# A change to a kernel

A Trainium2 kernel in Tile. Each change is traced through the code before it is run; then its result is given, and at the end why.

## The inputs

From the reference program:

~~~python
D_MODEL = 1024
BATCH = 1
SEQ = 256
DEPTH = 1
CHUNK = 64
Q_BLOCK = 128
SSD_INNER = D_MODEL // 2
SSD_HEAD_DIM = 64
SSD_HEADS = SSD_INNER // SSD_HEAD_DIM
SSD_GROUPS = 2
SSD_STATE = 128
SSD_CONV = 4
SSD_BC = SSD_GROUPS * SSD_STATE
XBC_DIM = SSD_INNER + 2 * SSD_BC
MLA_V = 64
MLA_HEADS = (D_MODEL - SSD_INNER) // MLA_V
MLA_NOPE = 64
MLA_ROPE = 32
Q_LORA = 384
KV_LORA = 256
ROPE_BASE = 10000.0
MIX_WIDTH = SSD_INNER + MLA_HEADS * MLA_V
OFF_Z = 0
OFF_XBC = OFF_Z + SSD_INNER
OFF_DT = OFF_XBC + XBC_DIM
OFF_QA = OFF_DT + SSD_HEADS
OFF_KVA = OFF_QA + Q_LORA
OFF_KR = OFF_KVA + KV_LORA
IN_COLS = OFF_KR + MLA_ROPE
N_EXPERTS = 32
TOP_K = 4
D_FF_EXPERT = 1024
SWIGLU_LIMIT = 7.0
SWIGLU_ALPHA = 1.702
MOE_BLOCK = 256
NORM_EPS = 1e-6
MAX_STREAM_OFFSET = 16384
kernel_name = 'hybrid_ssd_mla_moe_stream_block'
~~~

The reference program's inputs, by name, type and shape:

~~~text
x: float32 [1, 256, 1024]
c: float32 [1, 1024]
positions: int32 [1, 256]
w_ada: float32 [1, 1024, 6144]
b_ada: float32 [1, 6144]
pre_mix_norm: float32 [1, 1024]
w_in: float32 [1, 1024, 2216]
conv_w: float32 [1, 4, 1024]
conv_b: float32 [1, 1024]
dt_bias: float32 [1, 8]
a_log: float32 [1, 8]
d_skip: float32 [1, 8]
ssd_norm: float32 [1, 512]
q_a_norm: float32 [1, 384]
w_q_up: float32 [1, 384, 768]
kv_a_norm: float32 [1, 256]
w_kv_up: float32 [1, 256, 1024]
mla_norm: float32 [1, 512]
w_out: float32 [1, 1024, 1024]
post_mix_norm: float32 [1, 1024]
pre_ffn_norm: float32 [1, 1024]
w_router: float32 [1, 1024, 32]
b_router: float32 [1, 32]
w_gate_up: float32 [1, 32, 1024, 2048]
b_gate_up: float32 [1, 32, 2048]
w_down: float32 [1, 32, 1024, 1024]
b_down: float32 [1, 32, 1024]
post_ffn_norm: float32 [1, 1024]
~~~

## The kernel

This version passes the check below. Parts that the changes do not touch are left out, as marked.

~~~python
import math
from contextlib import ExitStack
import numpy as np
import concourse.bass as bass
import concourse.tile as tile
from concourse import mybir
F32 = mybir.dt.float32
F32R = mybir.dt.float32r
BF = mybir.dt.bfloat16
I32 = mybir.dt.int32
U32 = mybir.dt.uint32
AF = mybir.ActivationFunctionType
OP = mybir.AluOpType
AX = mybir.AxisListType
PSUM = bass.MemoryType.PSUM
D = 1024
S = 256
P = 128
TT = S // P
KT = D // P
# ... lines 21 to 23 left out
FF = 1024
FT = FF // P
CAP = 64
OV = 32
EPS = 1e-6
# ... lines 29 to 37 left out
def constants():
    c = np.zeros((P, IDW + CEND), np.float32)
    i = np.arange(P)
    same = (i[:, None] // CHUNK) == (i[None, :] // CHUNK)
# ... lines 42 to 48 left out
    c[:, CIO : CIO + CAP] = 1.0 + np.arange(CAP)[None, :]
# ... lines 50 to 56 left out
RING = 7
PAIRS = (("w0", "w1"), ("w2", "w3"), ("w4", "w5"), ("w6", "x0"), ("f2", "f3"), ("f4", "f5"), ("f0", "f6"), ("f7", "f8"), ("v1", "v3"))
HALF = {t: (i, j) for i, p in enumerate(PAIRS) for j, t in enumerate(p)}
class Stream:
    def __init__(self, alloc, tags):
        self.alloc, self.free, self.todo, self.held = alloc, list(tags), [], {}
        self.idle, self.pairs, self.want_small = {"x0"}, [], 0
    def want(self, name, load, pair=False):
        self.want_small += not pair
        self.todo.append((name, load, pair))
# ... lines 67 to 95 left out
    def done(self, name):
        self.add(self.held.pop(name)[1])
    def add(self, *tags):
        for t in tags:
            if isinstance(t, int):
                self.pairs.append(t)
            elif self.want_small and t[0] == "w":
# ... lines 103 to 106 left out
def body(ctx, tc, a, out, ne=NE):
    nc = tc.nc
    V, A, G, T, SP = nc.vector, nc.scalar, nc.gpsimd, nc.tensor, nc.sync
    sb = ctx.enter_context(tc.tile_pool(name="sb", bufs=1))
    whole = {}
    def tl(shape, name, tag=None, dt=F32):
        tag = tag or name
        if tag not in HALF:
            return sb.tile(shape, dt, tag=tag, name=name)
        i, j = HALF[tag]
        if i not in whole:
            whole[i] = pair(i, "".join(PAIRS[i]))
        return part_of(whole[i], j, shape)
# ... lines 120 to 129 left out
        return sb.tile([P, 4096], F32, tag=f"pair{tag}", name=name) if isinstance(tag, int) else tl([P, 2048], name, tag)
    idf = tl([P, IDW], "ident")
    A.dma_start(idf, a["cst"][:, 0:IDW])
    ident, freq = idf[:, :P], idf[:, P:]
    early = tl([E_END, P], "early")
    SP.dma_start(early[E_C : E_C + 8, :], a["c"].rearrange("b (k q) -> (b k) q", q=P))
    SP.dma_start(early[E_PM : E_PM + 8, :], a["pre_mix_norm"].rearrange("l (k q) -> (l k) q", q=P))
    SP.dma_start(early[E_B1 : E_B1 + 16, :], a["b_ada"][:, 0:2048].rearrange("l (k q) -> (l k) q", q=P))
# ... lines 138 to 140 left out
    x = tl([P, TT, D], "x")
    for t in range(TT):
        SP.dma_start(x[:, t, :], a["x"].rearrange("b (t p) d -> p (b t) d", p=P)[:, t, :])
# ... lines 144 to 151 left out
    wr = v2[:, 1792:2048].rearrange("p (k e) -> p k e", k=KT)
    bgr = tl([P, 4, P], "bgr")
    g1b = tl([P, D], "g1b")
    small = []
    def side(dst, src):
        small.append((dst, src))
    def rows(r, src, n):
        side(prm[r : r + n, :], src.rearrange("l (k q) -> (l k) q", q=P))
# ... lines 160 to 162 left out
    for r, src, n in ((0, a["b_ada"][:, 3072:5120], 8), (8, a["pre_ffn_norm"], 4)):
        side(prm2[r : r + n, :], src.rearrange("l (k q) -> (l k) q", q=2 * P))
# ... lines 165 to 168 left out
    for j, n in enumerate(("dt_bias", "a_log", "d_skip")):
        side(hd[:, j, :], a[n].to_broadcast([P, NH]))
    for j, o in enumerate((2048, 2560, 5120, 5632)):
        side(badd[32 * j : 32 * j + 1, :], a["b_ada"][:, o : o + 512])
    side(brt, a["b_router"].to_broadcast([P, NE]))
    side(wr.rearrange("p (j r) e -> p j (r e)", r=2), a["w_router"].rearrange("l (j p r) e -> p (l j) (r e)", p=P, r=2))
    side(bgr.rearrange("p r q -> p (r q)"), a["b_gate_up"].rearrange("l e (m q) -> (l e m) q", q=4 * P))
    side(g1b, a["post_mix_norm"].to_broadcast([P, D]))
    st_ = Stream(buffer, [f"w{j}" for j in range(RING)])
# ... lines 178 to 183 left out
    w_gu = a["w_gate_up"].rearrange("l e (j p r) c -> (l e) p j (r c)", p=P, r=2)
    w_dn = a["w_down"].rearrange("l e (j p r) c -> (l e) p j r c", p=P, r=4)
    def ld(view, src):
        def f(t):
            SP.dma_start(view(t), src)
        return f
    def want_mod(h, ks):
        for k0 in ks:
            def f(t, k0=k0):
                tv = t.rearrange("p (k s c) -> p k s c", k=2, s=2)
                for s in range(2):
                    SP.dma_start(tv[:, :, s, :], w_adh[:, k0 : k0 + 2, s, h, :])
            st_.want(f"mod{h}{k0}", f)
# ... lines 197 to 204 left out
    def ld_nat(k0):
        def f(t):
            tv = natv(t)
            SP.dma_start(tv[:, :, 0:392], w_in[:, k0 : k0 + 2, 1536:1928])
            SP.dma_start(tv[:, :, 392:424], w_in[:, k0 : k0 + 2, 2184:2216])
            SP.dma_start(tv[:, :, 424:680], w_in[:, k0 : k0 + 2, 1928:2184])
        return f
    def some(n):
        for _ in range(min(n, len(small))):
            dst, src = small.pop(0)
            def f(dst=dst, src=src):
                tc.keep_in_program_order(SP.dma_start(dst, src))
            st_.side(f)
    want_mod(0, (0, 2, 4, 6))
    for q in range(4):
        st_.want(f"xbc{2 * q}", ld(halves, w_in[:, 2 * q : 2 * q + 2, 512:1536]))
        if q < 2:
            want_mod(1, (4 * q,))
        st_.want(f"nat{2 * q}", ld_nat(2 * q))
        if q < 2:
            want_mod(1, (4 * q + 2,))
    some(8)
    for k0 in range(0, KT, 4):
        st_.want(f"z{k0}", ld(zv, w_in[:, k0 : k0 + 4, 0:512]))
    wq1 = v3[:, 0:768]
    side(wq1, w_q[:, 2, :])
    small.insert(0, small.pop())
    st_.want("wq0", ld(qv, w_q[:, 0:2, :]))
    some(4)
    st_.want("wkv", ld(halves, w_kv))
    some(2)
    def want_wo(*ks):
        for k0 in ks:
            st_.want(f"wo{k0}", ld(halves, w_out[:, k0 : k0 + 2, :]))
    for r in (1, 2):
        want_wo(*{2: (4, 6)}.get(r, ()))
        for k in range(KT):
            st_.want(f"ada{r}{k}", ld(lambda t: t, w_ada[:, k, 2048 * r : 2048 * r + 2048]))
            some(1)
# ... lines 244 to 272 stand in the diff
    onesb = tl([P, P], "onesb", dt=BF)
    V.memset(onesb, 1.0)
    epsc = tl([P, 1], "epsc")
    V.memset(epsc, EPS)
    epsw = tl([P, 1], "epsw")
    halfpi = tl([P, 1], "halfpi")
    V.memset(halfpi, math.pi / 2)
    scr = tl([P, 512], "scr", dt=BF)
    prT = tl([P, P], "prT")
    biasT = tl([P, 4 * P], "biasT")
    gate = tl([P, TT, NE], "gate")
    rkp = tl([P, TT, NE], "rkp")
    cnt = tl([1, NE], "cnt", dt=I32)
    md2 = tl([P, 2, KT], "md2")
    def d_of(q):
        return slice(256 * (q // 2) + q % 2, 256 * (q // 2) + 256, 2)
    def col(r):
        return prT[:, r : r + 1]
    def rstd_of(ss, n, width, name, r=None):
        m = tl([P, n], name + "m")
        A.activation(m, ss, AF.Sqrt, bias=epsc, scale=1.0 / width)
# ... lines 294 to 297 left out
    with ExitStack() as fc:
        ps = fc.enter_context(tc.tile_pool(name="ps", bufs=1, space=PSUM))
        turn = {}
        def bank(name, tag="A"):
            return ps.tile([P, 512], F32, tag=tag, name=name, bufs={"A": 4, "B": 2, "Z": 2}[tag])
        def two(shape, name):
            turn[name] = 1 - turn.get(name, 1)
            return tl(shape, name, f"{name}{turn[name]}")
        flip = [0]
        def evac(dst, src, eng=None):
# ... lines 308 to 310 left out
            if eng == "v":
                V.tensor_copy(dst, src)
            else:
                A.copy(dst, src)
        def transpose_rows(src, nk, evac_fn, tag, first=0):
            for k0 in range(first, nk, 2):
                b = bank("tr", tag)
                bv = b.rearrange("p (k t q) -> p k t q", k=2, t=TT)
                n = min(2, nk - k0)
                for k in range(n):
                    for t in range(TT):
                        T.transpose(bv[:, k, t, :], src[:, t, (k0 + k) * P : (k0 + k + 1) * P], ident)
                evac_fn(k0, n, b)
        pt = bank("pt", "B")
        T.transpose(pt[:, :E_END], early, ident[:E_END, :E_END])
        prE = tl([P, E_END], "prE")
        V.tensor_copy(prE, pt[:, :E_END])
        cact = tl([P, KT], "cact")
        A.activation(cact, prE[:, E_C : E_C + KT], AF.Silu)
        crep = v2[:, 1536:1792].rearrange("p (k e) -> p k e", k=KT)
        V.tensor_copy(crep, cact[:, :, None].to_broadcast([P, KT, 32]))
# ... lines 332 to 339 left out
        V.tensor_scalar(kk, kk, MAGIC, None, op0=OP.subtract)
        rest = 2 * math.pi
        for j, bits in enumerate((7, 9, 11, 24)):
            if j < 3:
                q = 2.0 ** (math.floor(math.log2(rest)) - bits + 1)
                cj = math.floor(rest / q) * q
            else:
                cj = float(np.float32(rest))
            rest -= cj
            V.scalar_tensor_tensor(ang, kk, -cj, ang, op0=OP.mult, op1=OP.add)
        V.tensor_scalar(ang, ang, 0.5, None, op0=OP.mult)
# ... lines 351 to 354 left out
        A.activation(ch_, ang, AF.Sin, bias=halfpi, scale=-1.0)
        cos = tl([P, TT, 16], "cos")
        sin = tl([P, TT, 16], "sin")
        V.scalar_tensor_tensor(sin, sh_, 2.0, ch_, op0=OP.mult, op1=OP.mult)
        V.scalar_tensor_tensor(cos, sh_, -2.0, sh_, op0=OP.mult, op1=OP.mult)
        V.tensor_scalar(cos, cos, 1.0, None, op0=OP.add)
        ssx = tl([P, TT], "ssx")
        xn = tl([P, TT, D], "xn", "f0")
        for t in range(TT):
            A.activation(xn[:, t, :], x[:, t, :], AF.Square, accum_out=ssx[:, t : t + 1])
        rx = rstd_of(ssx, TT, D, "rx")
        for t in range(TT):
            A.activation(xn[:, t, :], x[:, t, :], AF.Copy, scale=rx[:, t : t + 1])
        hT = tl([P, KT, S], "hT", "f1")
        hThl = pair(4, "hThl", F32R)
        hTh, hTl = (part_of(hThl, j, [P, KT, S]) for j in range(2))
        transpose_rows(xn, KT, lambda k0, n, b: evac(hT[:, k0 : k0 + n, :].rearrange("p k s -> p (k s)"), b[:, : n * S], "a"), "A")
        def split(w, i, n=2048, eng=V, parts=1, heng=A, own=None):
# ... lines 373 to 375 left out
            for i in range(parts):
                sl = slice(i * n // parts, (i + 1) * n // parts)
                if heng is A:
                    A.copy(hi[:, sl], w[:, sl])
                else:
                    tc.keep_in_program_order(heng.tensor_copy(hi[:, sl], w[:, sl]))
                eng.tensor_tensor(lo[:, sl], w[:, sl], hi[:, sl], op=OP.subtract)
# ... lines 383 to 387 left out
        a1 = tl([P, KT], "a1")
# ... lines 389 to 396 left out
        def mod_sum(h):
            b = bank("mo", "Z")
            for k0 in range(0, KT, 2):
                w = st_.take(f"mod{h}{k0}").rearrange("p (k s c) -> p k s c", k=2, s=2)
                for k in range(2):
                    for s in range(2):
                        o = 64 * k + 32 * s
                        T.matmul(b[o : o + 32, :], crep[:, k0 + k, :], w[:, k, s, :], start=k0 == 0, stop=k0 == KT - 2)
                st_.done(f"mod{h}{k0}")
            sums[h] = two([P, 512], "md")
            A.copy(sums[h], b)
        def mod_use(h):
            for j in range(4):
                T.matmul(mc[:, 8 * h + 2 * j : 8 * h + 2 * j + 2], sums[h][:, j * P : (j + 1) * P], sel, start=h + j == 0, stop=True,
                         skip_group_check=True)
            half = two([P, 2, 4], "mh")
            ksl = slice(4 * h, 4 * h + 4)
# ... lines 414 to 416 left out
            for j in range(4):
                k = 4 * h + j
                A.activation(hTh[:, k, :], hT[:, k, :], AF.Identity, bias=half[:, 0, j : j + 1], scale=a1[:, k : k + 1])
# ... lines 420 to 423 left out
        def split_xbc(q):
            w = [halves(v) for v in split(st_.take(f"xbc{2 * q}"), 5 + q % 2, parts=2)]
            st_.done(f"xbc{2 * q}")
            return w
        def in_xbc(q, w):
            k0 = 2 * q
            for k in (0, 1):
                for ct in range(8):
                    mm3(pa[ct // 2][:, ct % 2, :], [v[:, k, ct * P : (ct + 1) * P] for v in w], (hTh[:, k0 + k, :], hTl[:, k0 + k, :]),
                        k0 + k == 0 and ct % 2 == 0, k0 + k == KT - 1, skip_group_check=True)
        def split_nat(q):
            w = [natv(v) for v in split(st_.take(f"nat{2 * q}"), 7, 1360, eng=G)]
            st_.done(f"nat{2 * q}")
            return w
        def in_nat(q, w):
            k0 = 2 * q
            for k in (0, 1):
                for t in range(TT):
                    h = [v[:, k0 + k, t * P : (t + 1) * P] for v in (hTh, hTl)]
                    mm3(pn[t][:, :424], h, [v[:, k, 0:424] for v in w], k0 + k == 0 and t == 1, k0 + k == KT - 1, skip_group_check=True)
                    mm3(pn[2][:, t * 256 : t * 256 + 256], h, [v[:, k, 424:680] for v in w], k0 + k + t == 0, k0 + k == KT - 1,
                        skip_group_check=True)
# ... lines 446 to 462 left out
        T.transpose(pt[:, :R_END], prm[:R_END, :], ident[:R_END, :R_END])
        for r in range(2):
            T.transpose(pt[:, R_END + 12 * r : R_END + 12 * r + 12], prm2[:, r::2], ident[:12, :12])
# ... lines 466 to 470 left out
        for t in range(TT):
            V.tensor_copy(qkn[:, t, :QL], pn[t][:, 8 : 8 + QL])
            A.copy(qkn[:, t, QL:], pn[2][:, t * 256 : t * 256 + 256])
        ssq = tl([P, 2 * TT], "ssq")
        dtk = tl([P, TT, 40], "dtk")
        for t in range(TT):
            A.activation(scr[:, :QL], qkn[:, t, :QL], AF.Square, accum_out=ssq[:, t : t + 1])
            A.activation(scr[:, :KVL], qkn[:, t, QL:], AF.Square, accum_out=ssq[:, TT + t : TT + t + 1])
            V.tensor_copy(dtk[:, t, 0:8], pn[t][:, 0:8])
            V.tensor_copy(dtk[:, t, 8:40], pn[t][:, 392:424])
        ordered = tc.manual_schedule(engines={mybir.EngineType.PE})
        ordered.__enter__()
        qkT = part_of(qk, 1, [P, 5, S])
        def ev_gain(k0, n, b):
            for k in range(n):
                r = R_QA + k0 + k
                A.activation(qkT[:, k0 + k, :], b[:, k * S : (k + 1) * S], AF.Copy, scale=col(r))
# ... lines 488 to 490 left out
        def gate_in(k0):
            zc = zv(st_.take(f"z{k0 - k0 % 4}"))[:, k0 % 4 : k0 % 4 + 2, :]
# ... lines 493 to 495 left out
            A.copy(zt[:, 0], zc)
            G.tensor_tensor(zt[:, 1], zc, zt[:, 0], op=OP.subtract)
            if k0 % 4 == 2:
                st_.done(f"z{k0 - 2}")
            for k in range(2):
                for t in range(TT):
                    mm3(pz[t], [v[:, k0 + k, t * P : (t + 1) * P] for v in (hTh, hTl)], [zt[:, j, k, :] for j in range(2)], k0 + k == 0, k0 + k == KT - 1)
            if k0 == KT - 2:
# ... lines 504 to 506 left out
        def rope(dst, src, t, n, cos, sin):
            cb = cos[:, t, None, :].to_broadcast([P, n, 16])
            sb_ = sin[:, t, None, :].to_broadcast([P, n, 16])
            ts_ = [two([P, 4, 16], f"ro{m}_")[:, :n, :] for m in range(1, 5)]
# ... lines 511 to 516 left out
        def q_up(t, h):
# ... lines 518 to 522 left out
            bv = b[:, :384].rearrange("p (h c) -> p h c", h=4)
# ... lines 524 to 528 left out
        def kv_up(t, h):
# ... lines 530 to 533 left out
            bv = b.rearrange("p (h c) -> p h c", h=4)
# ... lines 535 to 539 left out
        ms = []
# ... lines 541 to 543 left out
        def weighed(k):
            w = st_.take(f"ada1{k}")
            for h in range(2):
                sl = slice(1024 * h, 1024 * h + 1024)
# ... lines 548 to 555 left out
        def ada(n=1):
            for _ in range(min(n, len(rows_left))):
# ... lines 558 to 560 left out
                done = (r, k) in ((1, 0), (2, KT - 1))
# ... lines 562 to 647 left out
        def qk_tr(h0):
            for src, dst in ((qn, qT), (kn, kT)):
                b = bank("qkt")
                bv = b.rearrange("p (h t q) -> p h t q", h=2, t=TT)
# ... lines 652 to 657 left out
        on = onx[:, 0:1024].rearrange("p (t c) -> p t c", t=TT)
# ... lines 659 to 661 left out
        at, prs = [], {}
        def score(i):
# ... lines 664 to 666 left out
            bv = b.rearrange("p (h k) -> p h k", h=per)
# ... lines 668 to 672 left out
            pr = two([P, 512], "pr")
            for h in range(per):
                A.activation(pr[:, h * kl : (h + 1) * kl], bv[:, h, :], AF.Exp, bias=mx[:, h : h + 1], scale=SCALE,
                             accum_out=den[:, t, h0 + h : h0 + h + 1])
            prs[i] = pr
        def turn_p(i):
            pr, tb = prs[i], at[3]
# ... lines 680 to 721 left out
        bn = tl([P, TT, 256], "bn")
# ... lines 723 to 725 left out
        def xc_tr(ct):
            b = bank("xt", "B")
            bv = b.rearrange("p (t c q) -> p t c q", t=TT, c=2)
# ... lines 729 to 740 left out
        def cb():
            b = bank("cb", "B")
            for t in range(TT):
                for g in range(2):
                    ts_ = slice(t * P, (t + 1) * P)
# ... lines 746 to 748 left out
        def state(c):
# ... lines 750 to 755 left out
            bv = heads(b)
# ... lines 757 to 777 left out
        def decay(t, h0):
            md = (two([P, 512], "md") if t == 0 else onx[:, 1024 + 128 * h0 : 1536 + 128 * h0]).rearrange("p (h l) -> p h l", h=4)
            b = bank("rr", "B")
            bv = b.rearrange("p (h l) -> p h l", h=4)
# ... lines 782 to 800 left out
        def ev_mix(off, r):
            def f(k0, n, b):
                for k in range(n):
                    h, bk = mixh[:, off + k0 + k, :], b[:, k * S : (k + 1) * S]
                    A.activation(h, bk, AF.Copy, scale=col(r + k0 + k))
# ... lines 806 to 808 left out
        def part(k, i, own=None):
            wo[k] = [halves(v) for v in split(st_.take(f"wo{k}"), i, parts=4, eng=G, heng=G if k >= 4 else A, own=own)]
            st_.done(f"wo{k}")
        def proj(t, h, ks):
            for k in ks:
                mm3(pm[2 * t + h], [v[:, k, t * P : (t + 1) * P] for v in (mixh, mixl)],
                    [v[:, k % 2, h * 512 : h * 512 + 512] for v in wo[k - k % 2]], k == 4, k == 3)
        tiles = [(t, h) for t in range(TT) for h in range(2)]
        def spread(dst, r, j):
            for h in range(2):
                b = bank("bc", "Z")
                T.matmul(b, ones[32 * (j + h) : 32 * (j + h) + 1, :], ms[r][32 * (j + h) : 32 * (j + h) + 1, :], start=True, stop=True)
                V.tensor_tensor(dst[:, h * 512 : h * 512 + 512], b, dst[:, h * 512 : h * 512 + 512], op=OP.mult)
        s2, a2 = md2[:, 0, :], md2[:, 1, :]
        wra = tl([P, KT, NE], "wra")
        def columns():
            b2 = prT[:, R_B2 : R_B2 + 16].rearrange("p (r h q) -> p r h q", r=2, h=2)
            for r in range(2):
                b = bank("mt2", "Z")
                for q in range(4):
                    T.transpose(b[:, q * P : (q + 1) * P], ms[r][:, d_of(q)], ident)
                bv = b.rearrange("p (q j m) -> p j q m", q=4, j=4)[:, 2 - 2 * r : 4 - 2 * r, :, 0]
                V.tensor_tensor(md2[:, r, :].rearrange("p (h q) -> p h q", h=2), bv, b2[:, r], op=OP.add)
            V.scalar_tensor_tensor(a2, a2, 1.0, prT[:, R_PF : R_PF + KT], op0=OP.add, op1=OP.mult)
            V.tensor_tensor(wra, wr, a2[:, :, None].to_broadcast([P, KT, NE]), op=OP.mult)
        def shift_logits():
            sw = tl([P, KT, NE], "sw", "prm")
            V.tensor_tensor(sw, wr, s2[:, :, None].to_broadcast([P, KT, NE]), op=OP.mult)
# ... lines 837 to 839 left out
            T.matmul(b[:, :NE], ones, sr, start=True, stop=True)
            V.tensor_tensor(brt, b[:, :NE], brt, op=OP.add)
        def bias_columns():
            pt = bank("pt", "B")
            bq = bgr.rearrange("p r q -> p (r q)")
            for r in range(4):
                T.transpose(pt[:, r * P : (r + 1) * P], bq[:, r::4], ident)
            evac(biasT.rearrange("p (n r) -> p r n", r=4), pt.rearrange("p (r n) -> p r n", r=4))
        def half_logits(src, h, tag, eng):
            b = bank("x2t", "B")
            for q in range(4):
                T.transpose(b[:, q * P : (q + 1) * P], src[:, h * 512 : h * 512 + 512][:, d_of(q)], ident)
# ... lines 852 to 857 left out
        def warm(n):
            b = bank("warm", "B")
            for _ in range(n):
                T.matmul(b, onesb, scr, start=True, stop=True)
# ... lines 862 to 936 left out
        part(0, 6, "f1")
# ... lines 938 to 948 left out
        spread(g1b, 0, 0)
# ... lines 950 to 955 left out
        st_.add(5)
# ... lines 957 to 966 left out
        def rstd2(ss, r):
            V.tensor_scalar(ss[:, 0:1], ss[:, 0:1], 1.0 / D, EPS, op0=OP.mult, op1=OP.add)
            A.activation(r, ss[:, 1:2], AF.Sqrt, bias=ss[:, 0:1], scale=1.0 / D)
            V.reciprocal(r, r)
        def mixed(t, h):
            sl = slice(h * 512, h * 512 + 512)
            A.activation(scr, pm[2 * t + h], AF.Square, accum_out=ssm[:, t, h : h + 1])
            V.tensor_tensor(pgs[t][:, sl], pm[2 * t + h], g1b[:, sl], op=OP.mult)
        def residual(t):
            rm = tl([P, 1], f"rm{t}")
            rstd2(ssm[:, t, :], rm)
            for h in range(2):
                sl = slice(h * 512, h * 512 + 512)
                V.scalar_tensor_tensor(x[:, t, sl], pgs[t][:, sl], rm, x[:, t, sl], op0=OP.mult, op1=OP.add)
                A.activation(scr, x[:, t, sl], AF.Square, accum_out=ss2[:, t, h : h + 1])
# ... lines 982 to 984 left out
        def chosen(t):
# ... lines 986 to 988 left out
            V.tensor_tensor(eq[:, t], cst[:, CE : CE + NE, None].to_broadcast([P, NE, 4]), ixf[:, t, None, :].to_broadcast([P, NE, 4]), op=OP.is_equal)
            with nc.allow_low_precision(reason="zeros and ones"):
# ... lines 991 to 1003 left out
        st_.add(4, 6, 7)
# ... lines 1005 to 1011 left out
        use = [half_logits(x[:, 1, :], h, f"pr{h}", "va"[h]) for h in range(2)]
# ... lines 1013 to 1015 left out
        st_.add(8)
        logits(1)
        chosen(1)
        warm(6)
        rank(1)
        pc_ = bank("ct")
        for t in range(TT):
            T.matmul(pc_[0:1, 0:NE], onesb[:, 0:1], mskb[:, t, :], start=t == 0, stop=t == TT - 1)
        tc.keep_in_program_order(V.tensor_copy(cnt, pc_[0:1, 0:NE]))
    mp = ctx.enter_context(tc.tile_pool(name="mp", bufs=1, space=PSUM))
    acc = tl([P, TT, D], "acc", "f1")
    iota = cst[:, CIO : CIO + CAP]
    def gather(e):
        oh = tl([P, TT, CAP], "oh", f"oh{e % 2}")
        for t in range(TT):
            V.tensor_scalar(oh[:, t, :], iota, rkp[:, t, e : e + 1], r2[:, t : t + 1], op0=OP.is_equal, op1=OP.mult)
        pg = mp.tile([P, 512], F32, tag="sm", name="pg")
        for t in range(TT):
            for h in range(2):
                T.matmul(pg[64 * h : 64 * h + 64, :], oh[:, t, :], x[:, t, h * 512 : h * 512 + 512], start=t == 0, stop=t == TT - 1)
# ... lines 1036 to 1056 stand in the diff
        A.copy(gs[0], gu[0])
        copy(gs[1], gu[1])
# ... lines 1059 to 1089 stand in the diff
        for f in range(FT):
            for g in range(2):
                ch = g ^ swap
                T.matmul(py[64 * g : 64 * g + 64, :], ac[:, f, :], wd(f, ch),
                         start=f == 0, stop=f == FT - 1)
        return py
    def keep_down(e, py):
        if e % 2 == 0:
            comb[0] = tl([P, 512], "cm0", "pv2")
            comb[1] = tl([P, 512], "cm1", "bn")
        A.copy(comb[e & 1][0:64, :], py[0:64, :])
        V.tensor_copy(comb[(e & 1) ^ 1][64:128, :], py[64:128, :])
    def spread_cols(es):
        go = tl([P, TT, 4, CAP], "go", "pt0")
        for t in range(TT):
            for j, ee in enumerate(es):
                V.tensor_scalar(go[:, t, j, :], iota, rkp[:, t, ee : ee + 1], gate[:, t, ee : ee + 1], op0=OP.is_equal, op1=OP.mult)
        return go
    def spread_mats(go, tag="bgr"):
        pg = mp.tile([P, 2, TT, P], F32, tag="sm", name="pgt")
        for ch in range(2):
            for t in range(TT):
                T.transpose(pg[:, ch, t, :], go[:, t, 2 * ch : 2 * ch + 2, :].rearrange("p j s -> p (j s)"), ident)
        gt = tl([P, 2, TT, P], "gtm", tag)
        A.copy(gt, pg)
        return gt
    bias_left = [(t, ch) for t in range(TT) for ch in range(2)]
    def scatter(lhs, rhs, bias=None, tag="pc", chs=(0, 1), ts=range(TT)):
        for t in ts:
            for ch in chs:
                pc = mp.tile([P, 512], F32, tag=tag, name="pc", bufs=2)
                if bias is not None and (t, ch) == bias_left[0]:
                    T.matmul(pc, bias[:, t, :], end[0:NE, D + ch * 512 : D + ch * 512 + 512], start=True, stop=False)
                T.matmul(pc, lhs(t, ch), rhs(ch), start=bias is None or (t, ch) != bias_left[0], stop=True)
                V.tensor_tensor(acc[:, t, ch * 512 : ch * 512 + 512], acc[:, t, ch * 512 : ch * 512 + 512], pc, op=OP.add)
    def warm(n):
        b = mp.tile([P, 512], F32, tag="tp", name="warm", bufs=2)
        for _ in range(n):
            T.matmul(b, onesb, scr, start=True, stop=True)
    ovs = tl([P, 4, 2, OV], "ovs")
    def ov_up(e, rk, wg, tag):
        ovt = tl([P, TT, 2, P], "ovt", tag)
        io = iota[:, :OV]
        oh = tl([P, TT, OV], "oho")
        go = tl([P, TT, 5, OV], "goo", "md1")
# ... lines 1135 to 1137 left out
        pg = mp.tile([P, 256], F32, tag="sm", name="pgo")
        for t in range(TT):
            for j in range(4):
                T.matmul(pg[OV * j : OV * j + OV, :], oh[:, t, :], x[:, t, j * 256 : j * 256 + 256], start=t == 0, stop=t == TT - 1)
        xg = tl([P, 256], "xgo", "pt1")
        A.copy(xg, pg)
        G.memset(go, 0.0)
        for t in range(TT):
            for j in (0, 2, 4):
                V.tensor_scalar(go[:, t, j, :], io, rk[:, t : t + 1], gate[:, t, e : e + 1], op0=OP.is_equal, op1=OP.mult)
        warm(5)
        pg = mp.tile([P, 2, 4, OV], F32, tag="sm", name="pgp")
        for c in range(2):
            T.transpose(pg[:, c].rearrange("p j s -> p (j s)"), xg[:, c::2], ident)
        xT = tl([P, KT, OV], "xTo", "pv0")
        V.tensor_tensor(xT.rearrange("p (j c) s -> p c j s", c=2), pg, a2.rearrange("p (j c) -> p c j", c=2)[:, :, :, None].to_broadcast([P, 2, 4, OV]), op=OP.mult)
        V.tensor_tensor(xT, xT, s2[:, :, None].to_broadcast([P, KT, OV]), op=OP.add)
        pg = mp.tile([P, TT, 2, P], F32, tag="sm", name="pgq")
        for t in range(TT):
            for ch in range(2):
                T.transpose(pg[:, t, ch, :], go[:, t, ch : ch + 4].rearrange("p j s -> p (j s)"), ident)
        A.copy(ovt, pg)
# ... lines 1160 to 1166 stand in the diff
        tp = mp.tile([P, 4, 2, 2, OV], F32, tag="sm", name="tpo")
        for c in range(4):
            T.transpose(tp[:, c].rearrange("p g h s -> p (g h s)"), gs[:, rows_of(c)], ident)
        warm(8)
        u = tl([P, 4, 2, 2, OV], "uo", "pv0")
        for g in range(2):
            bv = biasT[:, e * 16 + 8 * g : e * 16 + 8 * g + 8].rearrange("p (h c) -> p c h", h=2)
            V.tensor_tensor(u[:, :, g], tp[:, :, g], bv[:, :, :, None].to_broadcast([P, 4, 2, OV]), op=OP.add)
        V.tensor_scalar(u, u, 7.0, None, op0=OP.min)
        A.activation(ovs, u[:, :, 0], AF.Sigmoid, scale=1.702)
        V.tensor_scalar(u[:, :, 1], u[:, :, 1], -7.0, 1.0, op0=OP.max, op1=OP.add)
        V.tensor_tensor(ovs, ovs, u[:, :, 0], op=OP.mult)
        V.tensor_tensor(ovs, ovs, u[:, :, 1], op=OP.mult)
        return ovt
    def ov_down(wd, ovt):
        py = mp.tile([P, 512], F32, tag="py", name="pyo")
        for i in range(4):
            for z in range(2):
                f = 2 * i + z
                for ch in range(2):
                    o = 64 * z + 32 * ch
                    T.matmul(py[o : o + OV, :], ovs[:, f % 4, f // 4, :], wd(f, ch), start=i == 0, stop=i == 3)
        yo = tl([P, 512], "yo", "md1")
        A.copy(yo, py)
        scatter(lambda t, ch: ovt[:, t, ch, :], lambda ch: yo)
    def overflow(e, wg, wd, tag):
        n = nc.values_load(cnt[0:1, e : e + 1], min_val=0, max_val=S)
        with tc.If(n > CAP, label=f"more{e}"):
            rk = tl([P, TT], "rk")
            first = CAP + OV * (e % 2)
            def blocks():
                V.tensor_scalar(rk, rkp[:, :, e], float(first), None, op0=OP.subtract)
                with tc.For_i(0, (n - first + OV - 1) // OV, 1):
                    ov_down(wd, ov_up(e, rk, wg, tag))
                    V.tensor_scalar(rk, rk, float(OV), None, op0=OP.subtract)
            if first == CAP:
                blocks()
            else:
                with tc.If(n > first):
                    blocks()
                V.tensor_scalar(rk, rkp[:, :, e], float(CAP), None, op0=OP.subtract)
                ov_down(wd, ov_up(e, rk, wg, tag))
    def gates_by_expert():
        pg = mp.tile([P, TT, P], F32, tag="sm", name="pgb")
        for t in range(TT):
            T.transpose(pg[:NE, t, :], gate[:, t, :], ident)
        gT = tl([NE, TT, P], "gT", "prm")
        A.copy(gT, pg[:NE])
        return gT
    def gain():
# ... lines 1217 to 1224 stand in the diff
    xT = gathered(0, gather(0))
    e4 = tl([P, TT, 4], "e4")
    tc.keep_in_program_order(V.tensor_tensor(e4, m8[:, :, 0:4], m8[:, :, 0:1].to_broadcast([P, TT, 4]), op=OP.subtract))
    A.activation(e4, e4, AF.Exp)
    d4 = tl([P, TT], "d4")
    V.tensor_reduce(d4, e4, axis=AX.X, op=OP.add)
    V.reciprocal(d4, d4)
    V.tensor_tensor(e4, e4, d4[:, :, None].to_broadcast([P, TT, 4]), op=OP.mult)
    for t in range(TT):
        V.tensor_tensor(eq[:, t], eq[:, t], e4[:, t, None, :].to_broadcast([P, NE, 4]), op=OP.mult)
# ... lines 1235 to 1246 stand in the diff
            st_.done(f"dn{e}_{j}")
    bias = None
    last = ne - 1
# ... lines 1250 to 1262 stand in the diff
        if ahead:
            overflow(e, wg, wd, f"pr{(e + ahead) % 2}")
# ... lines 1265 to 1271 stand in the diff
            xTn = gathered(e + 1, xg)
        if e % 2 == 0 and e < last - 1:
            go = spread_cols((e, e + 1, e + 1, e))
# ... lines 1275 to 1282 stand in the diff
            st_.done(f"gu{e}_{j}")
        if e == 9:
            end = late[0]
            bias = gates_by_expert()
        pair = e > 0 and e % 2 == 0
        if pair and e < last - 1:
            scatter(lambda t, ch: gt[:, ch, t, :], lambda ch: comb[ch], bias)
# ... lines 1290 to 1354 stand in the diff
        if (t, h) == (1, 0):
            A.activation(acc[:, t, sl], acc[:, t, sl], AF.Copy, scale=rf)
# ... lines 1357 to 1366 stand in the diff
    normed(1, 0)
    normed(1, 1)
    for t, h in ((0, 0), (0, 1), (1, 1), (1, 0)):
        sl = slice(h * 512, h * 512 + 512)
        SP.dma_start(out[0, t * P : (t + 1) * P, sl], x[:, t, sl])
    ordered.__exit__(None, None, None)
_INS = ["x", "c", "positions", "w_ada", "b_ada", "pre_mix_norm", "w_in", "conv_w", "conv_b", "dt_bias", "a_log", "d_skip",
        "ssd_norm", "q_a_norm", "w_q_up", "kv_a_norm", "w_kv_up", "mla_norm", "w_out", "post_mix_norm", "pre_ffn_norm",
        "w_router", "b_router", "w_gate_up", "b_gate_up", "w_down", "b_down", "post_ffn_norm"]
def kernel(**inputs):
    import concourse.bacc as bacc
    from concourse.bass_utils import run_bass_kernel_spmd
    nc = bacc.Bacc("TRN2", target_bir_lowering=False, num_devices=1, dynamic_dma_scratch_size=256)
    arrays = {f"in_{n}": np.ascontiguousarray(inputs[n]) for n in _INS}
    arrays["in_cst"] = constants()
    aps = {n[3:]: nc.dram_tensor(n, v.shape, mybir.dt.from_np(v.dtype), kind="ExternalInput").ap() for n, v in arrays.items()}
    out = nc.dram_tensor("out_0", (1, S, D), F32, kind="ExternalOutput").ap()
    with tile.TileContext(nc, schedule_with_timeline_sim=True) as tc, ExitStack() as ctx:
        body(ctx, tc, aps, out)
    r = run_bass_kernel_spmd(nc, [arrays], core_ids=[0])
    return r.results[0]["out_0"]
~~~

## The check

Each version is built for the chip and then run in the instruction-level simulator with its race detector on. The run must end, and the outputs must be finite and agree with the reference within bounds. A version can fail by a data race, a semaphore race, a deadlock, NaN or inf, wrong values, a read of memory that it has not written, or a refusal by the build. The simulator fills memory that was never written with NaN and refuses most reads of bytes that still belong to an earlier tile. Tile gives a tile its slot at its first write; tiles of one tag take their slots in the order in which the code first writes them, while other ready work may be reordered; a deadlock over slots is found when the kernel is built.

## Change 1, to the kernel above

~~~diff
--- before.py
+++ after.py
@@ -244,29 +244,23 @@
     want_wo(0, 2)
     late = []
     def ld_end(t):
-        SP.dma_start(t[:, 0:D], a["post_ffn_norm"].to_broadcast([P, D]))
+        for h in range(2):
+            SP.dma_start(t[64 + 32 * h : 65 + 32 * h, D : D + 512], a["post_ffn_norm"][:, 512 * h : 512 * h + 512])
         SP.dma_start(t[0:NE, D : 2 * D], a["b_down"].rearrange("l e d -> (l e) d"))
-    def ld_last(ch):
+    w_guh = a["w_gate_up"].rearrange("l e (j p r) (g h c) -> (l e) p j (r g) h c", p=P, r=2, g=2, h=2)
+    def ld_half(e, h, i):
         def f(t):
-            def go(j, r0, n, c0, w):
-                SP.dma_start(halfv(t)[:, 4 * j + r0 : 4 * j + r0 + n, c0 : c0 + w], w_dn[ne - 1][:, j, r0 : r0 + n, 512 * ch + c0 : 512 * ch + c0 + w])
-            for c0, w in ((0, 256), (256, 256)) if ch else ((0, 512),):
-                go(0, 0, 4, c0, w)
-                if c0 == 0:
-                    go(1, 0, 4, c0, w)
-                else:
-                    go(1, 0, 2, c0, w)
-                    go(1, 2, 2, c0, w)
+            tv = t.rearrange("p (j m c) -> p j m c", j=2, m=4)
+            for j in range(2):
+                SP.dma_start(tv[:, j], w_guh[e][:, 2 * i + j, :, h, :])
         return f
-    def halfv(t):
-        return t.rearrange("p (f c) -> p f c", f=FT)
     for e in range(ne):
         if e == 8:
             st_.side(lambda: late.append(tl([P, 2 * D], "end", "v2")) or ld_end(late[0]))
         for j in range(KT // 2):
-            st_.want(f"gu{e}_{j}", ld(lambda t: t, w_gu[e][:, j]), True)
+            st_.want(f"gu{e}_{j}", ld(lambda t: t, w_gu[e][:, j]) if e < ne - 1 else ld_half(e, j // 2, j % 2), True)
         for j in range(2):
-            st_.want(f"dn{e}_{j}", ld(lambda t: t, w_dn[e][:, j].rearrange("p r c -> p (r c)")) if e < ne - 1 else ld_last(j), True)
+            st_.want(f"dn{e}_{j}", ld(lambda t: t, w_dn[e][:, j].rearrange("p r c -> p (r c)")), True)
     st_.pump()
     ones = tl([P, P], "ones")
     V.memset(ones, 1.0)
@@ -1036,21 +1030,21 @@
         xg = tl([P, 512], "xg", "pt1")
         A.copy(xg, pg)
         return xg
-    def gathered(e, xg):
+    def gathered(e, xg, tag=None):
         pg = mp.tile([P, 4, 2, CAP], F32, tag="sm", name="pgt")
         for q in range(4):
             T.transpose(pg[:, q].rearrange("p h s -> p (h s)"), xg[:, d_of(q)], ident)
-        xT = tl([P, KT, CAP], "xT", f"pr{e % 2}")
+        xT = tl([P, KT, CAP], "xT", tag or f"pr{e % 2}")
         V.tensor_tensor(xT.rearrange("p (h q) s -> p q h s", h=2), pg, a2.rearrange("p (h q) -> p q h", h=2)[:, :, :, None].to_broadcast([P, 4, 2, CAP]), op=OP.mult)
         V.tensor_tensor(xT, xT, s2[:, :, None].to_broadcast([P, KT, CAP]), op=OP.add)
         return xT
     def halves_of_up():
         return [mp.tile([P, 512], F32, tag="gu", name="gu", bufs=2) for _ in range(2)]
-    def up(gu, xT, ws, ks):
+    def up(gu, xT, ws, ks, hs=range(2)):
         for k in ks:
-            for h in range(2):
+            for h in hs:
                 for g in range(2):
-                    T.matmul(gu[h][64 * g : 64 * g + 64, :], xT[:, k, :], ws(k)[:, g * 1024 + h * 512 : g * 1024 + h * 512 + 512],
+                    T.matmul(gu[h][64 * g : 64 * g + 64, :], xT[:, k, :], ws(k, 2 * g + h),
                              start=k == 0, stop=k == KT - 1)
     def up_out(gu, tag, copy=V.tensor_copy):
         gs = [tl([P, 512], f"gs{h}", (tag, "md0")[h]) for h in range(2)]
@@ -1059,31 +1053,33 @@
         return gs
     def rows_of(c):
         return slice(c, 512, 4)
-    def act(e, gs, parts=1):
-        tp = [mp.tile([P, 4, 2, CAP], F32, tag="tp", name="tp", bufs=2) for _ in range(2)]
-        u = tl([P, FT, 2, CAP], "u", "g1b")
-        sg = tl([P, FT, CAP], "sg", "pv0")
-        ac = tl([P, FT, CAP], "ac", "pv1")
-        bv = biasT[:, e * 16 : e * 16 + 16].rearrange("p (g f) -> p f g", g=2)
-        for f in range(FT):
-            T.transpose(tp[f // 4][:, f % 4].rearrange("p g s -> p (g s)"), gs[f // 4][:, rows_of(f % 4)], ident)
-        n = FT // parts
-        def biased(i):
-            fs = slice(i * n, i * n + n)
-            for h in range(i * n // 4, (i + 1) * n // 4):
-                hs = slice(4 * h, 4 * h + 4)
-                V.tensor_tensor(u[:, hs], tp[h], bv[:, hs, :, None].to_broadcast([P, 4, 2, CAP]), op=OP.add)
-        biased(0)
-        for i in range(parts):
-            fs = slice(i * n, i * n + n)
+    def act(e, gs):
+        return Act(e).turn(gs, range(2)).biased(range(2)).rest(0, FT).ac
+    class Act:
+        def __init__(self, e):
+            self.tp = [mp.tile([P, 4, 2, CAP], F32, tag="tp", name="tp", bufs=2) for _ in range(2)]
+            self.u = tl([P, FT, 2, CAP], "u", "g1b")
+            self.sg = tl([P, FT, CAP], "sg", "pv0")
+            self.ac = tl([P, FT, CAP], "ac", "pv1")
+            self.bv = biasT[:, e * 16 : e * 16 + 16].rearrange("p (g f) -> p f g", g=2)
+        def turn(self, gs, hs):
+            for f in range(4 * hs[0], 4 * hs[-1] + 4):
+                T.transpose(self.tp[f // 4][:, f % 4].rearrange("p g s -> p (g s)"), gs[f // 4][:, rows_of(f % 4)], ident)
+            return self
+        def biased(self, hs):
+            for h in hs:
+                fs = slice(4 * h, 4 * h + 4)
+                V.tensor_tensor(self.u[:, fs], self.tp[h], self.bv[:, fs, :, None].to_broadcast([P, 4, 2, CAP]), op=OP.add)
+            return self
+        def rest(self, f0, f1):
+            fs = slice(f0, f1)
+            u, sg = self.u, self.sg
             V.tensor_scalar(u[:, fs], u[:, fs], 7.0, None, op0=OP.min)
             A.activation(sg[:, fs], u[:, fs, 0, :], AF.Sigmoid, scale=1.702)
             V.tensor_scalar(u[:, fs, 1, :], u[:, fs, 1, :], -7.0, 1.0, op0=OP.max, op1=OP.add)
             V.tensor_tensor(sg[:, fs], sg[:, fs], u[:, fs, 0, :], op=OP.mult)
-            V.tensor_tensor(ac[:, fs], sg[:, fs], u[:, fs, 1, :], op=OP.mult)
-            if i + 1 < parts:
-                biased(i + 1)
-        return ac
+            V.tensor_tensor(self.ac[:, fs], sg[:, fs], u[:, fs, 1, :], op=OP.mult)
+            return self
     comb = [None, None]
     def down(e, ac, wd, swap):
         py = mp.tile([P, 512], F32, tag="py", name="py")
@@ -1160,7 +1156,7 @@
         gu = mp.tile([P, 512], F32, tag="py", name="guo")
         for k in range(KT):
             for j in range(4):
-                T.matmul(gu[OV * j : OV * j + OV, :], xT[:, k, :], wg(k)[:, j * 512 : j * 512 + 512], start=k == 0, stop=k == KT - 1)
+                T.matmul(gu[OV * j : OV * j + OV, :], xT[:, k, :], wg(k, j), start=k == 0, stop=k == KT - 1)
         gs = tl([P, 512], "gso", "md1")
         A.copy(gs, gu)
         warm(2)
@@ -1217,8 +1213,10 @@
         for h in range(2):
             sl = slice(h * 512, h * 512 + 512)
             b = mp.tile([P, 512], F32, tag="pc", name="bc", bufs=2)
-            T.matmul(b, ones[64 + 32 * h : 65 + 32 * h, :], ms[1][64 + 32 * h : 65 + 32 * h, :], start=True, stop=True)
-            V.tensor_tensor(end[:, sl], b, end[:, sl], op=OP.mult)
+            r = slice(64 + 32 * h, 65 + 32 * h)
+            V.tensor_tensor(ms[1][r, :], ms[1][r, :], end[r, D : D + 512], op=OP.mult)
+            T.matmul(b, ones[r, :], ms[1][r, :], start=True, stop=True)
+            A.copy(end[:, sl], b)
         return end[:, 0:D]
     G.memset(acc, 0.0)
     gs = wd = gt = None
@@ -1235,12 +1233,16 @@
     V.tensor_reduce(gate, eq, axis=AX.X, op=OP.add)
     def weights_down(e):
         ts_ = [st_.take(f"dn{e}_{j}") for j in range(2)]
-        if e < ne - 1:
-            return lambda f, ch: ts_[f // 4][:, f % 4 * D + ch * 512 : f % 4 * D + ch * 512 + 512]
-        return lambda f, ch: halfv(ts_[ch])[:, f, :]
+        return lambda f, ch: ts_[f // 4][:, f % 4 * D + ch * 512 : f % 4 * D + ch * 512 + 512]
     def weights_up(e):
         ts_ = [st_.take(f"gu{e}_{j}") for j in range(KT // 2)]
-        return lambda k: ts_[k // 2][:, k % 2 * 2 * FF : k % 2 * 2 * FF + 2 * FF]
+        def quarter(k, j):
+            if e < ne - 1:
+                o = k % 2 * 2 * FF + 512 * j
+                return ts_[k // 2][:, o : o + 512]
+            o = k % 4 * 1024 + j // 2 * 512
+            return ts_[j % 2 * 2 + k // 4][:, o : o + 512]
+        return quarter
     def finish_down(e, ac, wd):
         keep_down(e, down(e, ac, wd, e & 1))
         for j in range(2):
@@ -1250,13 +1252,9 @@
     for e in range(ne):
         wg = weights_up(e)
         wdp, wd = wd, weights_down(e)
-        ahead = e in (0, 2, 3, last)
-        if e == last - 1:
-            finish_down(e - 1, ac, wdp)
+        ahead = e in (0, 2, 3)
         if e == last:
-            py = down(e - 1, ac, wdp, 0)
-            ylp = tl([P, 512], "yl", "pv2")
-            A.copy(ylp, py)
+            break
         gu = halves_of_up()
         tc.mark_branch_hint_location(f"more{e}", engines=[mybir.EngineType.PE])
         up(gu, xT, wg, range(0, 2))
@@ -1265,7 +1263,7 @@
             st_.done(f"gu{e}_0")
         if e < last - 1:
             xg = gather(e + 1)
-        if 0 < e < last - 1:
+        if 0 < e < last:
             finish_down(e - 1, ac, wdp)
         up(gu, xT, wg, range(2, 4))
         if e < last - 1:
@@ -1275,8 +1273,9 @@
         if e == 19:
             g2b = gain()
         up(gu, xT, wg, range(4, 8))
-        xT = xTn if e < last - 1 else xTl
-        gs = up_out(gu, "g1b", A.copy if e == last else V.tensor_copy)
+        if e < last - 1:
+            xT = xTn
+        gs = up_out(gu, "g1b")
         if not ahead:
             overflow(e, wg, wd, f"pr{(e + ahead) % 2}")
         for j in range(1 if ahead else 0, KT // 2):
@@ -1290,65 +1289,88 @@
             if bias is not None:
                 bias_left.pop(0)
                 bias = bias if bias_left else None
-        ac = act(e, gs, 2 if e == last else 1)
+        ac = act(e, gs)
         if pair and e == last - 1:
             scatter(lambda t, ch: gt[:, ch, t, :], lambda ch: comb[ch])
-        if e == last - 1:
-            gt = gtl
-        elif e % 2 == 0:
+        if e % 2 == 0 and e < last - 1:
             gt = spread_mats(go)
-        if e == last - 2:
-            xTl = gathered(last, gather(last))
+        if e == last - 6:
+            xTl = gathered(last, gather(last), "xl")
             gtl = spread_mats(spread_cols((last - 1, last - 1, last, last)), "cbs")
+    act_ = Act(last)
+    gu = halves_of_up()
+    parts = ((0, 512), (512, 256), (768, 256))
+    fin = {}
+    def ylp_into(t, ch, tag):
+        fin[t, ch] = mp.tile([P, 512], F32, tag=tag, name="fin", bufs=2)
+        if ch:
+            T.matmul(fin[t, ch], ident, acc[:, t, 512:1024], start=True, stop=False)
+        T.matmul(fin[t, ch], gtl[64 * ch : 64 * ch + 64, 0, t, :], ylp[64 * ch : 64 * ch + 64, :], start=not ch, stop=False)
+    tc.mark_branch_hint_location(f"more{last}", engines=[mybir.EngineType.PE])
+    up(gu, xTl, wg, range(0, 4), (0,))
+    py = down(last - 1, ac, wdp, 0)
+    ylp = tl([P, 512], "yl", "pv2")
+    A.copy(ylp, py)
+    up(gu, xTl, wg, range(4, 8), (0,))
+    gs = [tl([P, 512], f"gs{h}", ("g1b", "md0")[h]) for h in range(2)]
+    A.copy(gs[0], gu[0])
+    up(gu, xTl, wg, range(0, 2), (1,))
+    act_.turn(gs, (0,)).biased((0,)).rest(0, 4)
+    up(gu, xTl, wg, range(2, 4), (1,))
+    overflow(last, wg, wd, "pr0")
+    for t in range(TT):
+        ylp_into(t, 0, "pc")
+    up(gu, xTl, wg, range(4, 8), (1,))
+    A.copy(gs[1], gu[1])
     tc.keep_in_program_order(A.activation(epsw, epsc, AF.Sqrt))
     ssf = tl([P, TT, 3], "ssf")
-    parts = ((0, 512), (512, 256), (768, 256))
-    def gained(t, i):
-        c0, w = parts[i]
-        src = fin[t, i][:, 0:w] if i == 2 else acc[:, t, c0 : c0 + w]
-        V.tensor_tensor(acc[:, t, c0 : c0 + w], src, g2b[:, c0 : c0 + w], op=OP.mult)
-    def last_scatter(t, i, now=True):
-        c0, w = parts[i]
-        fv = fin[t, i][:, 0:w]
-        T.matmul(fv, gt[:, 1, t, :], yl[i], start=False, stop=True)
-        if i < 2:
-            V.tensor_tensor(acc[:, t, c0 : c0 + w], acc[:, t, c0 : c0 + w], fv, op=OP.add)
-            fv = acc[:, t, c0 : c0 + w]
-        A.activation(scr[:, 0:w], fv, AF.Square, accum_out=ssf[:, t, i : i + 1])
-        if i == 0:
-            V.tensor_scalar(ssf[:, t, 0:1], ssf[:, t, 0:1], 1.0 / D, EPS, op0=OP.mult, op1=OP.add)
-        elif i == 1:
-            V.scalar_tensor_tensor(ssf[:, t, 1:2], ssf[:, t, 1:2], 1.0 / D, ssf[:, t, 0:1], op0=OP.mult, op1=OP.add)
-        else:
-            A.activation(ssf[:, t, 2:3], ssf[:, t, 2:3], AF.Sqrt, bias=ssf[:, t, 1:2], scale=1.0 / D)
-        if now:
-            gained(t, i)
-    fin = {}
-    for i, tag in ((0, "gu"), (1, "pc"), (2, "tp")):
-        c0, w = parts[i]
-        ch = c0 // 512
-        for t in range(TT):
-            fin[t, i] = mp.tile([P, 512], F32, tag=tag, name="fin", bufs=2)
-            fv = fin[t, i][:, 0:w]
-            if i == 2:
-                T.matmul(fv, ident, acc[:, t, c0 : c0 + w], start=True, stop=False)
-            T.matmul(fv, gt[64 * ch : 64 * ch + 64, 0, t, :], ylp[64 * ch : 64 * ch + 64, c0 % 512 : c0 % 512 + w], start=i < 2, stop=False)
     ordered.__exit__(None, None, None)
     ordered = tc.manual_schedule(engines={mybir.EngineType.PE, mybir.EngineType.Activation, mybir.EngineType.DVE})
     ordered.__enter__()
+    pyl = [mp.tile([P, 512], F32, tag=tag, name="pyl") for tag in ("py", "sm")]
+    def down_part(fs, ch, c0=0, w=512):
+        for f in fs:
+            g = f % 2
+            T.matmul(pyl[ch][64 * g : 64 * g + 64, c0 : c0 + w], act_.ac[:, f, :], wd(f, ch)[:, c0 : c0 + w], start=f < 2, stop=f >= 6)
+    down_part(range(0, 4), 0)
+    act_.turn(gs, (1,)).biased((1,)).rest(4, 8)
+    down_part(range(0, 4), 1)
+    for t in range(TT):
+        ylp_into(t, 1, "gu")
+    down_part(range(4, 8), 0)
+    down_part(range(4, 8), 1, 0, 256)
+    down_part(range(4, 8), 1, 256, 256)
     yl = []
     for i, (c0, w) in enumerate(parts):
-        py = mp.tile([P, 512], F32, tag=("py", "sm", "py")[i], name="pyl")
-        for f0 in (0, 4):
-            for f in range(f0, f0 + 4):
-                g = f % 2
-                wv = wd(f, c0 // 512)[:, c0 % 512 : c0 % 512 + w]
-                T.matmul(py[64 * g : 64 * g + 64, 0:w], ac[:, f, :], wv, start=f < 2, stop=f >= 6)
         yl.append(tl([P, w], f"yl{i}", ("bn", "pt0", "md1")[i]))
-        A.copy(yl[i], py[:, 0:w])
-        if i:
-            for t in range(TT):
-                last_scatter(t, i - 1)
+        A.copy(yl[i], pyl[min(i, 1)][:, c0 % 512 : c0 % 512 + w])
+    def fin_of(t, i):
+        c0, w = parts[i]
+        return fin[t, min(i, 1)][:, c0 % 512 : c0 % 512 + w]
+    def gained(t, i):
+        c0, w = parts[i]
+        V.tensor_tensor(acc[:, t, c0 : c0 + w], fin_of(t, i) if i else acc[:, t, c0 : c0 + w], g2b[:, c0 : c0 + w], op=OP.mult)
+    def last_scatter(t, i):
+        T.matmul(fin_of(t, i), gtl[:, 1, t, :], yl[i], start=False, stop=True)
+    def squares(t, i):
+        c0, w = parts[i]
+        A.activation(scr[:, 0:w], fin_of(t, i) if i else acc[:, t, c0 : c0 + w], AF.Square, accum_out=ssf[:, t, i : i + 1])
+    def rooted(t):
+        V.tensor_scalar(ssf[:, t, 0:1], ssf[:, t, 0:1], 1.0 / D, EPS, op0=OP.mult, op1=OP.add)
+        V.scalar_tensor_tensor(ssf[:, t, 1:2], ssf[:, t, 1:2], 1.0 / D, ssf[:, t, 0:1], op0=OP.mult, op1=OP.add)
+    for i in range(3):
+        for t in range(TT):
+            last_scatter(t, i)
+    for t in range(TT):
+        V.tensor_tensor(acc[:, t, 0:512], acc[:, t, 0:512], fin[t, 0], op=OP.add)
+    for i in range(2):
+        for t in range(TT):
+            squares(t, i)
+    for i in range(2):
+        for t in range(TT):
+            gained(t, i)
+    for t in range(TT):
+        rooted(t)
     def normed(t, h):
         sl = slice(h * 512, h * 512 + 512)
         rf = ssf[:, t, 2:3]
@@ -1357,10 +1379,12 @@
             G.tensor_tensor(x[:, t, sl], x[:, t, sl], acc[:, t, sl], op=OP.add)
         else:
             V.scalar_tensor_tensor(x[:, t, sl], acc[:, t, sl], rf, x[:, t, sl], op0=OP.mult, op1=OP.add)
-    last_scatter(0, 2)
+    for t in range(TT):
+        squares(t, 2)
+        A.activation(ssf[:, t, 2:3], ssf[:, t, 2:3], AF.Sqrt, bias=ssf[:, t, 1:2], scale=1.0 / D)
+    gained(0, 2)
     V.reciprocal(ssf[:, 0, 2:3], ssf[:, 0, 2:3])
     normed(0, 0)
-    last_scatter(1, 2, False)
     V.reciprocal(ssf[:, 1, 2:3], ssf[:, 1, 2:3])
     normed(0, 1)
     gained(1, 2)
~~~

### Trace

1. The diff in order.
 - `ld_end`: `post_ffn_norm` goes to rows 64 and 96 of `end`, columns 1024:1536; `b_down` stays on rows 0:32.
 - `w_guh`, `ld_half`: expert 31's up weights are loaded by output half; its down weights now load like the others.
 - `gathered` gains `tag`; `up` gains `hs`; weight lookups become `wg(k, j)`.
 - `act` is split into class `Act`: tags `tp` (PSUM, bufs=2), `g1b`, `pv0`, `pv1` (SBUF, one slot each).
 - `gain`: multiplies row-wise in `ms[1]`, broadcasts by matmul, copies into `end[:, 0:D]`.
 - Loop: expert 31 breaks out; `finish_down(29)` moves into the middle of e=30; `xTl` and `gtl` are made at e=25 in tags `xl` and `cbs`.
 - Tail: up in halves, `overflow(31)` in the middle, `fin` tiles in `pc` and `gu`, `pyl` in `py` and `sm`, reordered finish.

2. `ld_end` and `gain`. Does the gain row land where it is read? h=0 writes `t[64:65, 1024:1536]`, h=1 writes `t[96:97, 1024:1536]`. `gain` reads `end[r, D : D + 512]` with r = 64:65, then 96:97. Both vector inputs start on the same partition, so they are in one quadrant. The matmul has K=1 from `ones[r, :]` and `ms[1][r, :]`. The copy writes columns 0:1024, disjoint from `b_down` at columns 1024:2048. `columns()` consumed `ms[1]` into `md2` earlier. The product is the same gate times norm as before. Closed.

3. Weight layout for expert 31. `(g h c)` splits 2048 columns as 2 × 2 × 512. `(r g)` merges strides 2048 and 1024 cleanly. Tile index is `2*h + i`, and the offset inside is `jl*2048 + (2r+g)*512`. The reader uses tile `j % 2 * 2 + k // 4` and offset `k % 4 * 1024 + j // 2 * 512`.
 - k=0, j=0: tile 0, offset 0.
 - k=3, j=2 (g=1, h=0): jl=1, r=1, giving 2048+1024+512 = 3584; the reader gives 3*1024+512 = 3584.
 - k=7, j=3 (g=1, h=1): tile 3, offset 3584 to 4096, the tile's end.

 The row is 256*(k//2)+2p+r, as before. `ov_up` passes j = 0..3 for columns 512*j, the same meaning. Closed.

4. Streamed pairs around the end. At the top of expert 31, `gu31` holds 4, `dn30` holds 2 and `dn31` holds 2, making 8 of the nine entries in `PAIRS`. Expert 30 has `gu30`, `dn29`, `dn30`, also 8, and releases `dn29` in `finish_down(29)`. The inner lines of `Stream` are left out, but the count is that of any ordinary middle iteration.

5. Pairing at e=30. `comb` is created by `keep_down(28)` during e=29 and completed by `keep_down(29)` during e=30. `gt` for (28, 29) was made at e=28. The scatter after `act(30)` uses both, so the order holds. `gtl` built at e=25 has `[:, 0]` = (30, 30) and `[:, 1]` = (31, 31); `ylp` from `down(30, ..., 0)` has half ch on rows 64ch. The indices agree.

6. Slots of `g1b` in the tail. `gs[0]` and `act_.u` share one slot. `turn(gs, (0,))` runs f = 0..3 and reads only `gs[0]`; `turn(gs, (1,))` runs f = 4..7 and reads only `gs[1]` in `md0`. So `gs[0]` has its last reader before `biased((0,))` first writes `u`. No cycle there.

7. Slots of `tp`. `act_.tp[0]` is written by the first `turn` and last read by `biased((0,))`. `tp[1]` is first written only after the overflow. `warm` inside `ov_up` takes `tp` between them, with two slots. This is satisfiable.

8. Slot of `pv0`, one buffer. Question: is `act_.sg` finished when `overflow(31)` needs that slot? The tail's order is:
 - `act_.turn(gs, (0,)).biased((0,)).rest(0, 4)`
 - `up(gu, xTl, wg, range(2, 4), (1,))`
 - `overflow(last, wg, wd, "pr0")`
 - `up(gu, xTl, wg, range(4, 8), (1,))`, then `A.copy(gs[1], gu[1])`
 - `act_.turn(gs, (1,)).biased((1,)).rest(4, 8)`

 `self.sg = tl([P, FT, CAP], "sg", "pv0")` gets its slot at `A.activation(sg[:, fs], ...)` in `rest(0, 4)`, columns f=0..3. The same tile is written and read again for f=4..7 in `rest(4, 8)`. It is one tile, so its release waits for all its accessors, including those later ones.
 Between the two, `ov_up` has `xT = tl([P, KT, OV], "xTo", "pv0")` and `u = tl([P, 4, 2, 2, OV], "uo", "pv0")`. `pv0` is not in `HALF`, so `tl` goes to `sb.tile(..., tag=tag)` in the pool with `bufs=1`. `xTo` is first written inside `tc.If(n > CAP, ...)` and needs `sg` released.

9. Can `rest(4, 8)` be moved ahead of the overflow to free the slot? It needs `u[:, 4:8]` from `biased((1,))`, which needs `tp[1]`, transposed on the tensor engine from `gs[1]`. That needs `gu[1]` complete, with k = 4..7 and h = 1. All of these tensor instructions are written after `overflow`, and `ordered = tc.manual_schedule(engines={mybir.EngineType.PE})` holds the tensor engine to program order until it is exited after `A.copy(gs[1], gu[1])` and the `epsw` activation. The transposes then come in the second manual schedule, with PE, Activation and DVE all in order. An `If` body is scheduled as one unit, so nothing outside can be slipped into it.
 The cycle is: `xTo` waits for release of `sg`; that waits for `rest(4, 8)`; that waits for tensor work after the overflow block; that waits for the block holding `xTo`.

10. Did the earlier form have this cycle? There, expert 31 had `ahead` true, so `overflow` ran before `act` had written `sg`; the ordinary experts also call it before `act`. In both cases `pv0` was free of a half-used `sg`. The change is what splits `sg` around the block. Whether any token count exceeds 64 at run time does not matter, since slots are assigned while the body is built.

11. Remaining places. `fin[t, 0]` takes `pc` after the overflow's scatter. `fin[t, 1]` takes `gu` after both copies of `gu[0]` and `gu[1]`. `down_part` starts at f=0 on rows 0:64 and f=1 on rows 64:128, different quadrants, and later column halves accumulate with `start` false; the Trainium skill's PSUM page says bits clear per bank and quadrant, so these starts do not disturb each other. `fin[t, 1]` starts once over all 512 columns, then adds. `yl` tiles in `bn`, `pt0` and `md1` follow finished users. The new tag `xl` adds 8*64*4 = 2048 bytes per partition, and the total cannot be formed from the printed lines.

12. Weighing. Layout, gain, PSUM bits and stream counts hold. The `pv0` cycle of steps 8 and 9 exists on every schedule and is met at build, before any value is computed. A space refusal is only possible. The forecast is a slot deadlock between `sg` and `xTo`.

Verdict before the run: it deadlocks (chance of passing: 5 in 100).

### Result

The version deadlocked.

~~~text
DeadlockException: Deadlock detected!
Tile xTo_13668 (needed by I-13593, BassTileConditionalBlock from kernel.py::1190) is waiting for a slot of tag 'pv0' of pool 'sb' (bufs=1); all of that tag's slots are held by sg_13518.
If the tiles on a line above must be live at the same time, raise bufs= for their tag or give some of them another tag.
  line 1408, in kernel: with tile.TileContext(nc, schedule_with_timeline_sim=True) as tc, ExitStack() as ctx:
~~~

## Why change 1 failed

Another version passed the same check. Against the failing version:

~~~diff
--- before.py
+++ after.py
@@ -1297,27 +1297,29 @@
         if e == last - 6:
             xTl = gathered(last, gather(last), "xl")
             gtl = spread_mats(spread_cols((last - 1, last - 1, last, last)), "cbs")
-    act_ = Act(last)
     gu = halves_of_up()
     parts = ((0, 512), (512, 256), (768, 256))
     fin = {}
     def ylp_into(t, ch, tag):
         fin[t, ch] = mp.tile([P, 512], F32, tag=tag, name="fin", bufs=2)
         if ch:
-            T.matmul(fin[t, ch], ident, acc[:, t, 512:1024], start=True, stop=False)
-        T.matmul(fin[t, ch], gtl[64 * ch : 64 * ch + 64, 0, t, :], ylp[64 * ch : 64 * ch + 64, :], start=not ch, stop=False)
+            T.matmul(fin[t, ch], ident, acc[:, t, 512:1024], start=True, stop=False, skip_group_check=True)
+        T.matmul(fin[t, ch], gtl[64 * ch : 64 * ch + 64, 0, t, :], ylp[64 * ch : 64 * ch + 64, :], start=not ch, stop=False, skip_group_check=ch == 1)
     tc.mark_branch_hint_location(f"more{last}", engines=[mybir.EngineType.PE])
     up(gu, xTl, wg, range(0, 4), (0,))
+    overflow(last, wg, wd, "pr0")
     py = down(last - 1, ac, wdp, 0)
     ylp = tl([P, 512], "yl", "pv2")
     A.copy(ylp, py)
+    for j in range(2):
+        st_.done(f"dn{last - 1}_{j}")
     up(gu, xTl, wg, range(4, 8), (0,))
-    gs = [tl([P, 512], f"gs{h}", ("g1b", "md0")[h]) for h in range(2)]
+    act_ = Act(last)
+    gs = [tl([P, 512], f"gs{h}", ("bn", "md0")[h]) for h in range(2)]
     A.copy(gs[0], gu[0])
     up(gu, xTl, wg, range(0, 2), (1,))
     act_.turn(gs, (0,)).biased((0,)).rest(0, 4)
     up(gu, xTl, wg, range(2, 4), (1,))
-    overflow(last, wg, wd, "pr0")
     for t in range(TT):
         ylp_into(t, 0, "pc")
     up(gu, xTl, wg, range(4, 8), (1,))
@@ -1331,7 +1333,8 @@
     def down_part(fs, ch, c0=0, w=512):
         for f in fs:
             g = f % 2
-            T.matmul(pyl[ch][64 * g : 64 * g + 64, c0 : c0 + w], act_.ac[:, f, :], wd(f, ch)[:, c0 : c0 + w], start=f < 2, stop=f >= 6)
+            T.matmul(pyl[ch][64 * g : 64 * g + 64, c0 : c0 + w], act_.ac[:, f, :], wd(f, ch)[:, c0 : c0 + w], start=f < 2, stop=f >= 6,
+                     skip_group_check=True)
     down_part(range(0, 4), 0)
     act_.turn(gs, (1,)).biased((1,)).rest(4, 8)
     down_part(range(0, 4), 1)
@@ -1351,7 +1354,7 @@
         c0, w = parts[i]
         V.tensor_tensor(acc[:, t, c0 : c0 + w], fin_of(t, i) if i else acc[:, t, c0 : c0 + w], g2b[:, c0 : c0 + w], op=OP.mult)
     def last_scatter(t, i):
-        T.matmul(fin_of(t, i), gtl[:, 1, t, :], yl[i], start=False, stop=True)
+        T.matmul(fin_of(t, i), gtl[:, 1, t, :], yl[i], start=False, stop=True, skip_group_check=i > 0)
     def squares(t, i):
         c0, w = parts[i]
         A.activation(scr[:, 0:w], fin_of(t, i) if i else acc[:, t, c0 : c0 + w], AF.Square, accum_out=ssf[:, t, i : i + 1])
~~~

The rule is in the message: tag `pv0` has `bufs=1`, and `xTo` waits while `sg` holds the slot. The code closes the loop. `rest(0, 4)` writes `sg` from `tl([P, FT, CAP], "sg", "pv0")`. After two more steps of `up` comes `overflow(last, wg, wd, "pr0")`, whose body writes `xT = tl([P, KT, OV], "xTo", "pv0")`. But `rest(4, 8)` still uses the same `sg`. It needs `biased((1,))`, hence the transposes of `gs[1]`, hence `up(gu, xTl, wg, range(4, 8), (1,))` and `A.copy(gs[1], gu[1])`. The manual schedule keeps that tensor work behind the conditional block, and the block is one unit. So `sg` cannot be released before the block, and the block cannot start before the release. The token count plays no part, because slots are given while the kernel is built.

Before the change the same tags were safe: expert 31 was in `ahead`, so its `overflow` came before `act` wrote `sg`, and `act` finished with `sg` in one go.

The repair moves `overflow(last, wg, wd, "pr0")` to just after `up(gu, xTl, wg, range(0, 4), (0,))`, ahead of every write of expert 31's `sg`. That cures the cycle. Moving `act_ = Act(last)` down is not what cures it, since a tile takes its slot at its first write; that move alone was not run.

On a chip. The build stops while the instructions are being ordered, so no program exists and nothing reaches a chip.

The trace in hindsight. The forecast was right. Steps 8 and 9 decided it: they named `pv0`, `sg` and `xTo`, the very three in the message, and the tensor order that shuts the loop. Recounted: offset 3584 for k=3, j=2; nine entries in `PAIRS`, eight in use; 8*64*4 = 2048 bytes for `xl`. Step 4 rests on left-out lines of `Stream`, and step 2 on an unprinted call of `columns()`. The passing version keeps `xl`, so the doubt about space closes. It also keeps the weight layout and the row-wise gain. Step 11 argued the PSUM groups from the bits alone; the repair adds `skip_group_check`, and whether the simulator would have refused without it was not run.

To carry over. When a change splits the work on a tile into two parts with a conditional block between them, list the tags written inside the block and check that none with a single slot is held by a tile whose later uses depend on work ordered after the block.
